# A change to a kernel

A Trainium2 kernel in Tile. Each change is traced through the code before it is run; then its result is given, and at the end why.

## The inputs

From the reference program:

~~~python
D_MODEL = 2048
BATCH = 1
SEQ = 512
DEPTH = 1
HG_HEADS = 8
HG_DK = 128
HG_DV = 128
HG_WIDTH = HG_HEADS * HG_DK
HG_CHUNK = 64
AT_HEADS = 16
AT_KV_HEADS = 4
AT_HEAD_DIM = 64
AT_GROUP = AT_HEADS // AT_KV_HEADS
AT_WIDTH = AT_HEADS * AT_HEAD_DIM
KV_WIDTH = AT_KV_HEADS * AT_HEAD_DIM
WINDOW = 128
BLOCK = 128
N_BUCKETS = 32
MAX_EXACT = N_BUCKETS // 2
MAX_DISTANCE = 128
D_FF = 4 * D_MODEL
N_BRANCH = 2
EPS = 1e-6
NEG_INF = -1e30
IN_WIDTH = 4 * HG_WIDTH + AT_WIDTH + 2 * KV_WIDTH + N_BRANCH * D_MODEL
IN_OFFSETS = (
    HG_WIDTH,
    2 * HG_WIDTH,
    3 * HG_WIDTH,
    4 * HG_WIDTH,
    4 * HG_WIDTH + AT_WIDTH,
    4 * HG_WIDTH + AT_WIDTH + KV_WIDTH,
    4 * HG_WIDTH + AT_WIDTH + 2 * KV_WIDTH,
    4 * HG_WIDTH + AT_WIDTH + 2 * KV_WIDTH + D_MODEL,
)
kernel_name = "hgrn2_swa_sink_gated_hybrid_block"
_first_inputs = setup_inputs
_narrow_inputs = setup_inputs
~~~

The reference program's inputs, by name, type and shape:

~~~text
x: float32 [1, 512, 2048]
c: float32 [1, 2048]
w_ada: float32 [1, 2048, 12288]
b_ada: float32 [1, 12288]
norm1_g: float32 [1, 2048]
norm2_g: float32 [1, 2048]
w_in: float32 [1, 2048, 9728]
hg_lb_logits: float32 [2, 1024]
hg_out_norm_g: float32 [1, 128]
q_norm_g: float32 [1, 64]
k_norm_g: float32 [1, 64]
attn_sinks: float32 [1, 16]
rel_bias_table: float32 [32, 16]
w_branch_hg: float32 [1, 1024, 2048]
w_branch_attn: float32 [1, 1024, 2048]
w_out: float32 [1, 2048, 2048]
w_ff1: float32 [1, 2048, 8192]
w_ff2: float32 [1, 8192, 2048]
~~~

## The kernel

This version passes the check below. Parts that the changes do not touch are left out, as marked.

~~~python
import math
from contextlib import ExitStack
import numpy as np
import concourse.bass as bass
import concourse.tile as tile
from concourse import mybir
from concourse._compat import with_exitstack
F32 = mybir.dt.float32
F32R = mybir.dt.float32r
AF = mybir.ActivationFunctionType
ALU = mybir.AluOpType
AX = mybir.AxisListType
PSUM = bass.MemoryType.PSUM
P = 128
T = 512
D = 2048
KT = 16
NH = 8
EPS = 1e-6
G0 = 12
HELD = (0, 2, 4, 8)
GF = 4
AHEAD = 2
PACE = 1.35
NACC = 3
NMX = 5
NADA = 12
FIRST = ("ident", "adaT")
FILL = 288
SKEW = (1, 3)
NDV = 4
SCH = ((0,), (1,), (2, 3), (4, 5), (), ())
BUFS = {"A": 32, "O": 25, "C": 16, "T": 6, "L": 5, "ada": 3, "raw": 3, "wt": 4, "B": 32, "S": 2}
WT = 7 * 2 * P
MLP = ("B", "S")
MID = ("O", "L")
class Plan:
    def __init__(self):
        self.clk = {"PE": 0.0, "DVE": 0.0, "ACT": 0.0}
        self.last = 0.0
        self.gens = []
        self.live = {}
    def op(self, eng, ns):
        now = self.clk["PE"]
        t = max(self.clk[eng], now if eng != "PE" else 0.0) + ns
        self.clk[eng] = t
        self.last = max(self.last, t + 200.0)
    def spawn(self, gen, rank=1):
        self.gens.append([rank, len(self.gens), 0.0, gen])
        self.gens.sort(key=lambda e: (e[0], e[1]))
    def drive(self, lag=2500.0):
        progress = True
        while progress:
            progress = False
            for e in list(self.gens):
                now = self.clk["PE"]
                if e[2] > now or max(self.clk["DVE"], self.clk["ACT"]) > now + (lag if e[0] < 9 else 1000.0):
                    continue
                self.last = now
# ... lines 60 to 62 left out
                except StopIteration:
                    self.gens.remove(e)
                    r = None
                progress = progress or r != "wait"
                if r != "wait":
                    break
    def until(self, cond):
        n = 0
        while not cond():
            self.drive()
            if not cond():
                self.clk["PE"] += 200.0
            n += 1
            assert n < 5000, "stuck"
@with_exitstack
def tile_block(ctx, tc, xT, cT, wada1, wada2, badaT, g1T, g2T, wg0, win, wbat, wbhg, wout, wfg, wfp, wst,
               wff2, lbT, hggT, qgT, kgT, sinks, table, ident_d, mask_d, onehot_d, neg_d, outT):
    nc = tc.nc
    pl = Plan()
    PE, G, SP = nc.tensor, nc.gpsimd, nc.sync
    fst = ctx.enter_context(tc.tile_pool(name="fst", bufs=1))
    act = ctx.enter_context(tc.tile_pool(name="act", bufs=1))
    cst = ctx.enter_context(tc.tile_pool(name="cst", bufs=1))
    tiny = ctx.enter_context(tc.tile_pool(name="tiny", bufs=1))
    psA = ctx.enter_context(tc.tile_pool(name="psA", bufs=NACC, space=PSUM))
    psM = ctx.enter_context(tc.tile_pool(name="psM", bufs=NMX, space=PSUM))
    dram = ctx.enter_context(tc.tile_pool(name="dram", bufs=1, space=bass.MemoryType.DRAM))
    cst.tile([P, FILL], F32, name="fill")
    late = ctx.enter_context(ExitStack())
    pools = {"mid": late.enter_context(tc.tile_pool(name="mid", bufs=1))}
    def home(tag):
        return pools["mlp"] if tag in MLP else pools["mid"] if tag in MID else act
    uid = [0]
    def nm(s):
        uid[0] += 1
        return f"{s}_{uid[0]}"
    def free_size(ap):
        n = 1
        for s in ap.shape[1:]:
            n *= s
        return n
    def tt(out, in0, in1, op):
        nc.vector.tensor_tensor(out=out, in0=in0, in1=in1, op=op)
        pl.op("DVE", free_size(out) * 1.04 + 70)
    def stt(out, in0, scalar, in1, op0, op1):
        nc.vector.scalar_tensor_tensor(out=out, in0=in0, scalar=scalar, in1=in1, op0=op0, op1=op1)
        pl.op("DVE", free_size(out) * 1.04 + 70)
    def ts(out, in0, s1, op0, s2=None, op1=None):
        if op1 is None:
            nc.vector.tensor_scalar(out=out, in0=in0, scalar1=s1, scalar2=None, op0=op0)
        else:
            nc.vector.tensor_scalar(out=out, in0=in0, scalar1=s1, scalar2=s2, op0=op0, op1=op1)
        pl.op("DVE", free_size(out) * 0.6 + 70)
    def vcopy(out, in_):
        nc.vector.tensor_copy(out=out, in_=in_)
        pl.op("DVE", free_size(out) * 1.04 + 70)
    tab = [None]
    SETS = {AF.Exp: 6, AF.Ln: 6, AF.Sigmoid: 2}
    def act_set(n):
        if tab[0] != n:
            if n == 6:
                nc.scalar.preload_act_table_set("natural_log_exp_and_others")
            tab[0] = n
            pl.op("ACT", 1283)
    def sact(out, in_, func, **kw):
        need = SETS.get(func)
        c = free_size(out) * 0.833 + 100 + (93 if "accum_out" in kw else 0)
        if need is not None:
            act_set(need)
        nc.scalar.activation(out=out, in_=in_, func=func, **kw)
        pl.op("ACT", c)
    def mm(out, lhsT, rhs, start=True, stop=True):
        PE.matmul(out, lhsT=lhsT, rhs=rhs, start=start, stop=stop)
        pl.op("PE", max(free_size(rhs) / 2.4, 25) * (1 if lhsT.dtype == F32R else 4))
    def tr(out, in_):
        PE.transpose(out=out, in_=in_, identity=ident)
        pl.op("PE", 107)
    def take(tag, shape=None, dt=F32, name=None):
        pl.live[tag] = pl.live.get(tag, 0) + 1
        return home(tag).tile(shape or [P, T], dt, tag=tag, bufs=BUFS[tag], name=nm(name or tag))
    def drop(tag, n=1):
        pl.live[tag] -= n
        assert pl.live[tag] >= 0, tag
    def room(tag, n=1):
        return pl.live.get(tag, 0) + n <= (NMX if tag == "mx" else BUFS[tag])
    def need(tag, n=1):
        while not room(tag, n):
            yield "wait"
    def mx():
        pl.live["mx"] = pl.live.get("mx", 0) + 1
        return psM.tile([P, T], F32, tag="mx", name=nm("mx"))
    def acc():
        return psA.tile([P, T], F32, tag="acc", name=nm("acc"))
    def small(n=4):
        return tiny.tile([P, n], F32, tag="s", bufs=8, name=nm("s"))
    def cload(name, shape, src, dt=F32):
        t = (fst if name in FIRST else cst).tile(shape, dt, name=name)
        G.dma_start(out=t, in_=src)
        return t
    c_sb = cload("c_sb", [P, KT], cT)
    x_t = []
    for kt in range(KT):
        t = take("C")
        SP.dma_start(out=t, in_=xT[:, kt, :])
        x_t.append(t)
    g1_sb = cload("g1_sb", [P, KT], g1T)
    adaT = cload("adaT", [P, 96], badaT)
# ... lines 170 to 181 left out
    mask = cst.tile([P, P], mybir.dt.uint8, name="mask")
    eps = cst.tile([P, 1], F32, name="eps")
    nc.vector.memset(eps, EPS)
    ones = cst.tile([P, P], F32, name="ones")
    nc.vector.memset(ones, 1.0)
    one = ones[:, 0:1]
    sel = cst.tile([P, 1], F32, name="sel")
# ... lines 189 to 191 left out
    bones = cst.tile([P, P], F32, name="bones")
# ... lines 193 to 195 left out
    adaq = cst.tile([P, 16, 4], F32, name="adaq")
    cdram = dram.tile([P, KT], F32, name="cdram")
    cd = cdram[:, :]
    G1 = cst.tile([P, KT], F32, name="G1")
    G2 = cst.tile([P, KT], F32, name="G2")
    c_act = cst.tile([P, KT], F32, name="c_act")
    lb = cst.tile([P, NH], F32, name="lb")
    oml = cst.tile([P, NH], F32, name="oml")
# ... lines 204 to 207 left out
    def split(src, hi, lo):
        sact(hi, src, AF.Copy)
        tt(lo, src, hi.bitcast(F32), ALU.subtract)
    def mm3(ps, whi, wlo, x, first, last):
        mm(ps, whi, x[0], first, False)
        mm(ps, whi, x[1], False, False)
        mm(ps, wlo, x[0], False, last)
    def newton(ps, s, y, w):
        stt(w, ps, EPS / s, w, ALU.add, ALU.mult)
        ts(w, w, -0.5 * s, ALU.mult, 1.5, ALU.add)
        tt(y, y, w, ALU.mult)
    def rstd_g(ps, s, y, w):
        sact(w, ps, AF.Ln, bias=eps, scale=s)
        sact(y, w, AF.Exp, scale=-0.5)
        sact(w, y, AF.Square)
        yield
        newton(ps, s, y, w)
    def run(gen):
        for _ in gen:
            pass
    items = []
    loads = []
    def add_load(src, n):
        loads.append((src, n))
        return len(loads) - 1
    def add_item(ld, c0, w, emit, pre=None, post=None, prep=None):
        items.append((ld, c0, w, emit, pre, post, prep or split_plain))
    def wt():
        return act.tile([P, WT], F32R, tag="wt", bufs=BUFS["wt"], name=nm("wt"))
    def split_plain(raw):
        t = wt()
        hi, lo = t[:, 0:T], t[:, T:2 * T]
        split(raw, hi, lo)
        return hi, lo
    def add_tile(srcs, xs, post, pre=None):
        cell = {}
        nk = 8 * len(srcs)
        for hf, src in enumerate(srcs):
            ld = add_load(src, 1024)
            for q in range(2):
                k0 = hf * 8 + q * 4
                def emit(hi, lo, k0=k0):
                    x = xs(k0 + 4)
                    if k0 == 0:
                        cell["ps"] = acc()
                    for k in range(4):
                        mm3(cell["ps"], hi[:, k * P:(k + 1) * P], lo[:, k * P:(k + 1) * P], x[k0 + k], k0 + k == 0,
                            k0 + k == nk - 1)
                        if k == 1:
                            pl.drive()
                end = k0 + 4 == nk
                add_item(ld, q * T, T, emit, pre if k0 == 0 else None, (lambda: post(cell["ps"])) if end else None)
    def ready(tiles):
        def get(k):
            pl.until(lambda: len(tiles) >= k)
            return tiles
        return get
    def halves(w, n):
        return [w[n, :, 0:1024], w[n, :, 1024:2048]]
    ahead_of = {}
# ... lines 268 to 272 left out
    def pump_loads():
        done = items[state["split"]][0] if state["split"] < len(items) else len(loads)
        while state["load"] < len(loads) and state["load"] < done + BUFS["raw"]:
            src, n = loads[state["load"]]
            if state["load"] in doubled and not room("S") and not room("T", 5):
                return
            raw = act.tile([P, n], F32, tag="raw", bufs=BUFS["raw"], name=nm("raw"))
            if state["load"] in doubled:
                n -= 2 * P
                raw = raw[:, 0:n]
                full, src = src, src[:, 0:n]
            SP.dma_start(out=raw, in_=src)
            if state["load"] in doubled:
                c = 2 * P
                tag = "S" if room("S") else "T"
                s = take(tag)
                SP.dma_start(out=s, in_=src[:, 0:2 * c])
                G.dma_start(out=s.rearrange("p (n c) -> p n c", c=c),
                            in_=full[:, None, 3 * c:4 * c].to_broadcast([P, 2, c]), accum_op=ALU.add)
                raw = (raw, s, tag)
            raws[state["load"]] = raw
            state["load"] += 1
    def pump_splits(upto):
        while state["split"] < min(upto + 1, len(items)):
            ld, c0, w, *_, prep = items[state["split"]]
            wts[state["split"]] = prep(raws[ld][:, c0:c0 + w]) if prep is split_plain else prep(*raws[ld])
            state["split"] += 1
    def step(ahead=AHEAD, drive=True):
        i = state["item"]
        state["item"] += 1
        pump_loads()
        pump_splits(i + ahead_of.get(i, ahead))
        pump_loads()
        _, _, _, emit, pre, post, _ = items[i]
        if pre:
            pre()
        emit(*wts.pop(i))
        if post:
            post()
        if todo:
            todo.pop(0)()
        if drive:
            pl.drive()
    def ada_step(a, raw, kt):
        if kt == 0:
            ts(a, raw, c_act[:, 0:1], ALU.mult)
        else:
            stt(a, raw, c_act[:, kt:kt + 1], a, ALU.mult, ALU.add)
    def ada_cols(a, ps, w):
        for j in range(4):
            mm(ps[:, j:j + 1], a[:, j * P:(j + 1) * P], w)
    def ada_acc():
        return pools["mid"].tile([P, T], F32, tag="aa", bufs=1, name=nm("aa"))
    def ada_rest():
        n = 0
        raw = []
        def fetch(n):
            while len(raw) < min(n + BUFS["ada"], 256):
                t = pools["mid"].tile([P, T], F32, tag="ada", bufs=BUFS["ada"], name=nm("ada"))
                SP.dma_start(out=t, in_=wada2[len(raw)])
                raw.append(t)
        fetch(0)
        for g in range(4):
# ... lines 336 to 353 left out
            for q in range(1, 4):
                tt(t, t, adaq[:, :, q], ALU.add)
            tt(adaT[:, d], t, adaT[:, d], ALU.add)
            yield
    h = []
    ev = {}
    def evac_to(key, tag, func):
        def post(ps):
            pl.until(lambda: room(tag))
            t = take(tag)
            sact(t, ps, func)
            ev[key] = t
        return post
    def evac_silu(key, tag):
        def post(ps):
            pl.until(lambda: room(tag))
            t = take(tag)
            sact(t, ps, AF.Sigmoid)
            tt(t, ps, t, ALU.mult)
            ev[key] = t
        return post
# ... lines 375 to 377 left out
    def start_evac(i, j, ps):
        last = j == KT // 2 - 1
        key = skeys[i]
        if i in HELD:
            if not last:
                return
            src = ps
        else:
            if j == 0:
                sums[i] = take("O")
                sact(sums[i], ps, AF.Copy)
            else:
                tt(sums[i], ps, sums[i], ALU.add)
            drop("mx")
            src = sums[i]
        if last:
            if i < len(akeys):
                if i in HELD:
                    evac_to(key, "O", AF.Copy)(src)
                else:
                    ev[key] = src
                return
            if key[0] in ("q", "g"):
                evac_silu(key, "C")(src)
            else:
                evac_to(key, "C", AF.Copy if key[0] == "v" else AF.Sigmoid)(src)
            if i in HELD[NACC:]:
                drop("mx")
            elif i not in HELD:
                drop("O")
    held = {}
    for j in range(KT // 2):
        for g in range(G0 // 2):
            if g % 2 == 0:
                ld = add_load(wg0[j, g // 2], 1024)
            def emit(hi, lo, j=j, g=g):
                for s in range(2):
                    i = 2 * g + s
                    if i not in HELD:
                        ps = mx()
                    elif j == 0:
                        ps = held[i] = acc() if i in HELD[:NACC] else mx()
                    else:
                        ps = held[i]
                    stop = i not in HELD or j == KT // 2 - 1
                    for k in range(2):
                        c = slice((2 * s + k) * P, (2 * s + k + 1) * P)
                        mm3(ps, hi[:, c], lo[:, c], h[2 * j + k], (i not in HELD or j == 0) and k == 0, stop and k == 1)
                    start_evac(i, j, ps)
            add_item(ld, (g % 2) * T, T, emit)
    n_start = len(items)
    widx = [0]
    def next_win():
        n = widx[0]
        widx[0] += 1
        return halves(win, n)
    hx = ready(h)
    for hd in range(NH):
        if hd == 2:
            for kk in akeys:
                add_tile(next_win(), hx, evac_to((1, kk), "O", AF.Copy))
        for kk in ("f", "q", "v", "g"):
            key = (kk, hd)
            if key in skeys:
                continue
            if kk == "f":
                add_tile(next_win(), hx, evac_to(key, "C", AF.Sigmoid))
            elif kk == "v":
                add_tile(next_win(), hx, evac_to(key, "C", AF.Copy))
            else:
                add_tile(next_win(), hx, evac_silu(key, "C"))
    n_mix = len(items)
    m = {}
    sig = {}
    xb = {0: [], 1: []}
    mg = []
    def gate_post(br, n):
        def post(ps):
            pl.until(lambda: room("T"))
            t = take("T")
            sact(t, ps, AF.Sigmoid)
            sig[br, n] = t
        return post
    def branch_post(br, n):
        def post(ps):
            s = sig.pop((br, n))
            if br == 0:
                pl.until(lambda: room("C"))
                m[n] = take("C")
                tt(m[n], ps, s, ALU.mult)
# ... lines 468 to 475 left out
    def split_raw(src, dst):
        for t in src:
            yield from need("O", 2)
            hi, lo = take("O", dt=F32R), take("O", dt=F32R)
            split(t, hi, lo)
            drop("O")
            dst.append((hi, lo))
            yield
    def split_hg():
        yield from split_raw(ohg, xb[1])
    def split_m():
        for n in range(KT):
            while n not in msdone:
                yield "wait"
            hi, lo = take("A", dt=F32R), take("A", dt=F32R)
            split(m[n], hi, lo)
            drop("C")
            mg.append((hi, lo))
            yield
    msdone = {}
    def gates_done(ps):
        gate_post(1, KT - 1)(ps)
        drop("A", 32)
        pl.spawn(split_m(), 0)
# ... lines 500 to 504 left out
                def post(ps, br=br, n=n - SKEW[br]):
                    branch_post(br, n)(ps)
                    if br == 1:
                        msdone[n] = True
# ... lines 509 to 512 left out
    def xload(n):
        def pre():
            xr[n] = take("T")
            SP.dma_start(out=xr[n], in_=xT[:, n, :])
        return pre
    def out_post(n):
        def post(ps):
# ... lines 520 to 531 left out
            if n == KT - 2:
                pl.until(lambda: not pl.gens)
                late.close()
                pools["mlp"] = late.enter_context(tc.tile_pool(name="mlp", bufs=1))
# ... lines 536 to 541 left out
    HALF = [slice(0, T // 2), slice(T // 2, T)]
# ... lines 543 to 545 left out
    def part(xs, c):
        return xs[0][:, c], xs[1][:, c]
    def out_part(q, c, ps):
        hi, lo = kept[q]
        for k in range(4):
            mm3(ps[:, c], hi[:, k * P:(k + 1) * P], lo[:, k * P:(k + 1) * P], part(mg[4 * q + k], c), q + k == 0,
                q + k == 6)
    def x1_half(c, ps):
        stt(x1[-1][:, c], ps[:, c], adaT[:, 47:48], sqs["x"][:, c], ALU.mult, ALU.add)
        sact(sqs["q"][:, c], x1[-1][:, c], AF.Square)
    def sum_half(c):
        mm(sqs["ps"][:, c], ones, sqs["a"][:, c], True, False)
        mm(sqs["ps"][:, c], ones, sqs["q"][:, c], False, True)
    def norm_half(c):
        run(rstd_g(sqs["ps"][:, c], 1.0 / D, sqs["r"][:, c], sqs["w"][:, c]))
    def make_h2(kt, c=slice(0, T)):
        scale_h2(kt, c)
        shift_h2(kt, c)
    def scale_h2(kt, c=slice(0, T)):
        if kt == len(h2):
            h2.append((take("A", dt=F32R), take("A", dt=F32R)))
        if kt not in bare:
            bare[kt] = take("B")
        t = bare[kt]
        stt(t[:, c], x1[kt][:, c], G2[:, kt:kt + 1], sqs["r"][:, c], ALU.mult, ALU.mult)
    def shift_h2(kt, c=slice(0, T)):
        hi, lo = part(h2[kt], c)
        t = bare[kt]
        b = adaT[:, 48 + kt:49 + kt]
        sact(hi, t[:, c], AF.Identity, bias=b)
        stt(lo, t[:, c], b, hi.bitcast(F32), ALU.add, ALU.subtract)
    def last_start():
        xload(KT - 1)()
        sqs["x"] = xr.pop(KT - 1)
        sqs["ps"] = mx()
        x1.append(take("C"))
        kept.clear()
    def last_emit(q):
        def emit(hi, lo):
            a, b = HALF
            i = state["item"]
            kept.append((hi, lo))
            pl.until(lambda: len(mg) >= 4 * q + 4)
            if q == 0:
                sqs["pa"], sqs["pb"] = acc(), acc()
            out_part(q, a, sqs["pa"])
            if q < 3:
                return
            sqs["q"] = take("T")
            x1_half(a, sqs["pa"])
            drop("A", 32)
            out_part(0, b, sqs["pb"])
            pump_splits(i)
            sum_half(a)
            sqs["r"], sqs["w"] = take("T"), take("T")
            norm_half(a)
            out_part(1, b, sqs["pb"])
            make_h2(0, a)
            pump_splits(i + 1)
            out_part(2, b, sqs["pb"])
            out_part(3, b, sqs["pb"])
            x1_half(b, sqs["pb"])
            drop("T")
            make_h2(1, a)
            kept.clear()
# ... lines 611 to 617 left out
    def first_part(kt, w, c):
        for i in range(GF):
            o = slice(i * P, (i + 1) * P)
            mm3(gf[i][:, c], w[0][:, o], w[1][:, o], part(h2[kt], c), kt == 0 and c.start == 0, kt == KT - 1)
    def first_emit(kt):
        def emit(hi, lo):
            a, b = HALF
            if kt == 0:
                gf.extend(mx() for _ in range(GF))
            if kt >= 4:
                if kt + 3 < KT:
                    scale_h2(kt + 3)
                if kt + 2 < KT:
                    shift_h2(kt + 2)
                first_part(kt, (hi, lo), slice(0, T))
                return
            kept.append((hi, lo))
            first_part(kt, kept[kt], a)
            if kt == 0:
                sum_half(b)
                drop("T", 2)
                make_h2(2, a)
                norm_half(b)
                drop("T")
                drop("mx")
            elif kt == 1:
                make_h2(3, a)
                make_h2(0, b)
                make_h2(1, b)
            elif kt == 2:
                make_h2(2, b)
                make_h2(3, b)
            else:
                for k in range(4):
                    first_part(k, kept[k], b)
                    if k < 2:
                        pump_splits(state["item"] + k)
                        scale_h2(4 + k)
                    if 0 < k < 3:
                        shift_h2(3 + k)
                    if k == 2:
                        scale_h2(6)
        return emit
    def first_post():
        drop("T")
        pl.spawn(first_evac(), 0)
    def first_evac():
        for p in gf:
            ff1_post(0)(p)
            drop("mx")
            yield
    for kt in range(KT):
        if kt % 2 == 0:
            ld = add_load(wfg[kt // 2], 1024)
        if kt in (2, 3):
            ahead_of[len(items)] = 3 - kt
        add_item(ld, (kt % 2) * T, T, first_emit(kt), None, first_post if kt == KT - 1 else None)
    NG = 64 // GF
    a_t = {g: [] for g in range(NG)}
    tb = {}
    sd = cst.tile([P, KT // 2], F32, name="sd")
    def shift_diff():
        sh = adaT[:, 48:64].rearrange("p (j c) -> p j c", c=2)
        tt(sd, sh[:, :, 0], sh[:, :, 1], ALU.subtract)
    def t_sums(j):
        a, b = HALF
        e, o = bare[2 * j], bare[2 * j + 1]
        sb = adaT[:, 49 + 2 * j:50 + 2 * j]
        x, y = take("T"), take("T")
        tt(x[:, a], e[:, b], e[:, a], ALU.subtract)
        stt(x[:, b], x[:, a], sb, o[:, b], ALU.subtract, ALU.subtract)
        stt(y[:, a], e[:, b], sd[:, j:j + 1], o[:, b], ALU.add, ALU.subtract)
        tt(y[:, b], o[:, b], o[:, a], ALU.subtract)
        tt(y[:, b], y[:, b], x[:, a], ALU.subtract)
        drop("B", 2)
        tb[j] = [x, y]
    def t_split(j):
        a, b = HALF
        x, y = tb[j]
        hi, lo = take("B", dt=F32R), take("B", dt=F32R)
        split(y, hi, lo)
        drop("T")
        z = take("B", [P, 2, T // 2], F32R)
        split(x[:, b], z[:, 0, :], z[:, 1, :])
        tb[j] = [x, (z[:, 0, :], z[:, 1, :]), (hi[:, a], lo[:, a]), (hi[:, b], lo[:, b])]
    def t_last(j):
        a, b = HALF
        hi, lo = part(h2[2 * j], b)
        split(tb[j][0][:, a], hi, lo)
        drop("T")
        tb[j][0] = (hi, lo)
    def hidden(r, g):
        hi, lo = take("B", dt=F32R), take("B", dt=F32R)
        split(r, hi, lo)
        drop("T")
        a_t[g].append((hi, lo))
    def relu2(ps):
        r = take("T")
        sact(r, ps, AF.Relu)
        sact(r, r, AF.Square)
        return r
    def ff1_post(g):
        def post(ps):
            hidden(relu2(ps), g)
        return post
    waiting = []
    def split_waiting(g):
        rs = list(waiting)
        waiting.clear()
        if rs:
            todo.append(lambda: [hidden(r, g) for r in rs])
    def ff2_post(g, n):
        def post(ps):
            stt(x1[n], ps, adaT[:, 80 + n:81 + n], x1[n], ALU.mult, ALU.add)
            if g == NG - 1:
                SP.dma_start(out=outT[n], in_=x1[n])
            if n == KT - 1:
                drop("B", 2 * GF)
                split_waiting(g + 1)
        return post
    B22, B11, B12, S1, S3, S2, S4 = range(0, WT, 2 * P)
    def split_seven(raw, s13, tag):
        hi, lo = wt(), wt()
# ... lines 741 to 753 left out
    def seven_pair(p, now):
        g = p // 2
        cell = {}
        def take_banks():
            if now:
                cell["b"] = [mx() for _ in range(4)]
            else:
                cell["b"] = [mx()] + [acc() for _ in range(3)]
        def unit(u):
            def emit(hi, lo):
                a, b = HALF
                if u == 0:
                    take_banks()
                b0, b1, b2, b3 = cell["b"]
                for kp in range(2):
                    j = 2 * u + kp
                    pl.until(lambda: len(tb.get(j, ())) == 4 and isinstance(tb[j][0], tuple))
                    e, o = h2[2 * j], h2[2 * j + 1]
                    t1, t2, t3, t4 = tb[j]
                    first, last = j == 0, j == KT // 2 - 1
                    for ps, c, w, x in ((b0, a, B11, part(e, a)), (b1, a, B12, part(o, a)), (b1, b, S2, t2),
                                        (b2, a, S3, t3), (b2, b, S1, t1), (b3, a, B22, t4), (b3, b, S4, part(o, b))):
                        w += kp * P
                        mm3(ps[:, c], hi[:, w:w + P], lo[:, w:w + P], x, first and c is a,
                            last and (c is b or ps is b0))
            return emit
        def sums1():
            b0, b1, _, _ = cell["b"]
            e1 = cell["e1"] = take("T", [P, 2, T // 2])
            e2 = cell["e2"] = take("T", [P, 2, T // 2])
            sact(e2[:, 0, :], b0[:, HALF[0]], AF.Copy)
            tt(e1, b1.rearrange("p (n c) -> p n c", n=2), e2[:, 0:1, :].to_broadcast([P, 2, T // 2]), ALU.add)
        def sums2():
            e1, e2, b2 = cell["e1"], cell["e2"], cell["b"][2].rearrange("p (n c) -> p n c", n=2)
            tt(e2, e1[:, 1:2, :].to_broadcast([P, 2, T // 2]), b2, ALU.subtract)
            tt(e1[:, 1, :], e2[:, 0, :], b2[:, 1, :], ALU.subtract)
        def sums3():
# ... lines 791 to 804 left out
            else:
                waiting.extend([r0, r1])
        def post():
            todo.extend([sums1, sums2, sums3])
# ... lines 809 to 813 left out
    def ff2_group(g):
        kept2 = {}
        def flush():
            while todo:
                todo.pop(0)()
        for n in range(KT):
# ... lines 820 to 822 left out
            def part2(n, ks):
                hi, lo, ps = kept2[n]
                for k in ks:
                    mm3(ps, hi[:, k * P:(k + 1) * P], lo[:, k * P:(k + 1) * P], a_t[g][k], k == 0, k == 3)
            def emit(hi, lo, n=n, early=early, part2=part2):
                kept2[n] = (hi, lo, mx() if n < 3 and not early or early and n == 3 else acc())
                if not early:
                    pl.until(lambda: len(a_t[g]) == GF)
                    part2(n, range(4))
                    return
                part2(n, range(2))
                if n == 0:
                    flush()
                if n == 3:
                    for m in range(4):
                        part2(m, range(2, 4))
            def post(n=n, early=early):
                for m in range(4) if early else (n,):
                    ff2_post(g, m)(kept2.pop(m)[2])
                    if m == 3 and early or m < 3 and not early:
                        drop("mx")
            if early:
                ahead_of[len(items)] = 3 - n
            elif n == KT - 1 and g < NG - 1:
                ahead_of[len(items)] = 1
            add_item(ld, (n % 2) * T, T, emit, None, post if not early or n == 3 else None)
    def tiles45(i):
        def post(ps):
            waiting.append(relu2(ps))
            if i == 1:
                rest = lambda: None
                todo.append(lambda: (t_last(0), t_last(1)))
                for j in range(2, KT // 2):
                    if j == 6:
                        todo.extend([rest] * (16 - len(todo)))
                    if j > 5:
                        todo.append(lambda j=j: (t_sums(j), t_split(j), t_last(j)))
                    else:
                        todo.extend([lambda j=j: (t_sums(j), t_split(j)), lambda j=j: t_last(j), rest])
        return post
    for i in range(2):
        add_tile(halves(wfp, i), ready(h2), tiles45(i), (lambda: todo.extend(
            [shift_diff, lambda: t_sums(0), lambda: t_split(0), lambda: t_sums(1), lambda: t_split(1)])) if i == 1 else None)
    ff2_group(0)
    for g in range(1, NG):
# ... lines 868 to 871 left out
    def make_lb():
        mxl = small(8)
        tt(mxl, lbl[:, 0, :], lbl[:, 1, :], ALU.max)
        d = tiny.tile([P, 2, NH], F32, tag="s16", bufs=1, name=nm("s16"))
        for r in range(2):
            tt(d[:, r, :], lbl[:, r, :], mxl, ALU.subtract)
        sact(d, d, AF.Exp)
        den = small(8)
        tt(den, d[:, 0, :], d[:, 1, :], ALU.add)
        nc.vector.reciprocal(out=den, in_=den)
        tt(lb, d[:, 0, :], den, ALU.mult)
        ts(oml, lb, -1.0, ALU.mult, 1.0, ALU.add)
        ts(qg_sb, qg_sb, 0.125, ALU.mult)
    rv = dram.tile([16, 383], F32, name="rv")
    rap = rv[:, :]
    def bias_rows():
        psb = mx()
        mm(psb[0:16, 0:383], tab_sb, oneh)
        tt(negc, psb[0:16, 0:383], negc, ALU.add)
        drop("mx")
        G.dma_start(out=rv, in_=negc)
        drop("T", 2)
    def startup():
        nf = [0]
        raw = {}
        def prefetch(n):
            while nf[0] < min(n, 8 * KT):
                j, kt = divmod(nf[0], KT)
                raw[j, kt] = take("O")
                SP.dma_start(out=raw[j, kt], in_=wada1[j, kt])
                nf[0] += 1
        prefetch(NADA)
        ps = mx()
        for kt in range(KT):
            sq = take("T")
            sact(sq, x_t[kt], AF.Square)
            if kt % 2 == 0:
                sq0 = sq
            else:
                tt(sq, sq0, sq, ALU.add)
                mm(ps, ones, sq, kt == 1, kt == KT - 1)
                drop("T", 2)
        c32 = take("L", [P, KT, 32])
        vcopy(c32, c_act[:, :, None].to_broadcast([P, KT, 32]))
        r1, w = take("T"), take("T")
        run(rstd_g(ps, 1.0 / D, r1, w))
        drop("T")
        drop("mx")
        for kt in range(2):
            tt(x_t[kt], x_t[kt], r1, ALU.mult)
        make_lb()
        cell = {}
        def ada_round(j, r):
            nd = NDV if j else 0
            if r == 0:
                cell["ps"] = mx()
                if nd:
                    cell["a"] = ada_acc()
            ps = cell["ps"]
            for g in range(4):
                kt = 4 * r + g
                if kt < nd:
                    ada_step(cell["a"], raw.pop((j, kt)), kt)
                else:
                    mm(ps[32 * g:32 * g + 32, :], c32[:, kt, :], raw.pop((j, kt)), 4 * r == nd, r == 3)
                drop("O")
            prefetch(KT * j + 4 * r + 4 + NADA)
            if r == 3:
                cell["s"] = take("L")
                if nd:
                    stt(cell["s"], ps, sel, cell["a"], ALU.mult, ALU.add)
                else:
                    sact(cell["s"], ps, AF.Copy)
                drop("mx")
        def ada_end(j):
            cell["ps"] = mx()
            ada_cols(cell["s"], cell["ps"], one if NDV and j else sel)
            drop("L")
        def make_h(j):
            c0 = 2 * j
            ps = cell["ps"]
            tt(adaT[:, 16 + c0:18 + c0], ps[:, 2:4], adaT[:, 16 + c0:18 + c0], ALU.add)
            tt(adaT[:, c0:c0 + 2], ps[:, 0:2], adaT[:, c0:c0 + 2], ALU.add)
            drop("mx")
            stt(G1[:, c0:c0 + 2], adaT[:, 16 + c0:18 + c0], 1.0, g1_sb[:, c0:c0 + 2], ALU.add, ALU.mult)
            for kt in (c0, c0 + 1):
                t, s, b = x_t[kt], G1[:, kt:kt + 1], adaT[:, kt:kt + 1]
                hi, lo = take("A", dt=F32R), take("A", dt=F32R)
                if j == 0:
                    sact(hi, t, AF.Identity, scale=s, bias=b)
                    ts(t, t, s, ALU.mult, b, ALU.add)
                    tt(lo, t, hi.bitcast(F32), ALU.subtract)
                else:
                    stt(t, t, s, r1, ALU.mult, ALU.mult)
                    sact(hi, t, AF.Identity, bias=b)
                    stt(lo, t, b, hi.bitcast(F32), ALU.add, ALU.subtract)
                drop("C")
                h.append((hi, lo))
        for r in range(4):
            ada_round(0, r)
            if r == 0:
                pump_loads()
            if r == 2:
                bias_rows()
        pump_splits(1)
        ada_end(0)
        make_h(0)
        for j in range(8):
            if j == 6:
                mask_load()
            for g in range(G0 // 2):
                step(2, drive=False)
                if j < 7:
                    for r in SCH[g]:
                        if r < 4:
                            ada_round(j + 1, r)
                        elif r == 4:
                            ada_end(j + 1)
                        else:
                            make_h(j + 1)
        drop("T")
        drop("L")
    oat = []
    def k_norm(raw):
        yield from need("L", 3)
        yield from need("mx")
# ... lines 998 to 1000 left out
        p2 = mx()
        mm(p2, bones, sq)
        yield
        yield from rstd_g(p2, 1.0 / 64, y, sq)
        drop("mx")
        stt(raw, raw, kg_sb, y, ALU.mult, ALU.mult)
        drop("L", 2)
    def q_rstd(tiles, out):
# ... lines 1009 to 1012 left out
        for t in tiles:
            sqs4.append(take("L"))
            sact(sqs4[-1], t, AF.Square)
            ts(t, t, qg_sb, ALU.mult)
        yield
        for j in range(4):
            mm(p2[32 * j:32 * j + 32, :], bones[:, ::4], sqs4[j])
        drop("L", 4)
        yield
        yield from need("L")
        sq = take("L")
        sact(sq, p2, AF.Copy)
        drop("mx")
        yield
# ... lines 1027 to 1032 left out
        v, y, w = (tiny.tile([P, 32], F32, tag="q32", bufs=3, name=nm("q32")) for _ in range(3))
        ts(v.rearrange("p (n j) -> p n j", j=8), p2.rearrange("p (n j) -> p n j", j=P)[:, :, ::16], 1.0 / 64, ALU.mult,
           EPS, ALU.add)
        drop("mx")
        yield
        sact(y, v, AF.Ln)
        sact(y, y, AF.Exp, scale=-0.5)
# ... lines 1040 to 1045 left out
    def att_unit(c, n, i, st):
        qn, kn, vn, rq, bias, o = st["q"], st["k"], st["vn"], st["rq"][0], st["bias"], st["o"]
# ... lines 1048 to 1074 left out
        for j in range(4):
            L = ls[j // 2][:, j % 2, 0:w]
# ... lines 1077 to 1080 left out
        for j in range(4):
            L = ls[j // 2][:, j % 2, 0:w]
# ... lines 1083 to 1120 left out
        bias = []
# ... lines 1122 to 1128 left out
        def v_nat():
            yield from need("mx")
            pst = mx()
            for n in range(4):
                tr(pst[:, n * P:(n + 1) * P], vT[:, n * P:(n + 1) * P])
            yield
            sact(vT.rearrange("p (n c) -> p n c", c=P), pst.rearrange("p (n c) -> p n c", c=P), AF.Copy)
            drop("mx")
        def part(g):
            yield from g
            fin.append(1)
# ... lines 1140 to 1149 left out
        def unit(n, i):
            yield from att_unit(c, n, i, st)
            st["done"] += 1
# ... lines 1153 to 1163 left out
    def mask_load():
        hgc["m"] = take("L", [P, P], mybir.dt.uint32)
        G.dma_start(out=hgc["m"], in_=mask_d)
    def hg_consts():
        vcopy(mask, hgc["m"])
        drop("L")
        hgc["rmask"] = take("C")
        nc.vector.memset(hgc["rmask"], 1.0)
        nc.vector.memset(hgc["rmask"].rearrange("p (n c) -> p n c", c=64)[:, :, 0:1], 0.0)
        hgc["smz"] = take("C", [P, 4, P])
        nc.vector.memset(hgc["smz"], 0.0)
        hgc["kez"] = take("C", [P, 8, 64])
        nc.vector.memset(hgc["kez"], 0.0)
        hgc["kfree"] = hgc["sfree"] = 0
    def chunks(t):
        return t.rearrange("p (n c) -> p n c", c=64)
    def hgrn(hd):
        def wait(k):
            while (k, hd) not in ev:
                yield "wait"
# ... lines 1184 to 1194 left out
        sact(f2, f2, AF.Ln, scale=2.0 ** 64)
# ... lines 1196 to 1209 left out
        sact(bm, bm, AF.Exp, scale=-1.0)
        sact(bl, bl, AF.Exp, scale=-1.0)
# ... lines 1212 to 1306 left out
        sact(y, y, AF.Exp, scale=-0.5)
# ... lines 1308 to 1322 left out
        t = take("O")
        stt(t, po, hgg_sb, ev["g", hd], ALU.mult, ALU.mult)
        drop("mx")
        drop("C")
        ohg.append(t)
        if hd == NH - 1:
            drop("C", 3)
    ctx.enter_context(tc.manual_schedule())
    startup()
    assert state["item"] == n_start
# ... lines 1333 to 1338 left out
    pl.spawn(ada_rest(), 9)
    while state["item"] < len(items):
        if state["item"] == n_mix:
            pl.until(lambda: len(oat) == 8)
        step()
_HQ, _HF, _HI, _HG, _AQ, _AK, _AV, _GH, _GA = 0, 1024, 2048, 3072, 4096, 5120, 5376, 5632, 7680
def _aq_cols(c, j):
    a, b = _AQ + (8 * c + j) * 64, _AQ + (8 * c + 4 + j) * 64
    return list(range(a, a + 64)) + list(range(b, b + 64))
def _bucket(dist):
    n = np.maximum(dist, 0)
    nf = np.maximum(n, 1).astype(np.float32)
    large = 16 + (np.log(nf / np.float32(16)) / np.float32(math.log(8.0)) * np.float32(16)).astype(np.int32)
    return np.where(n < 16, n, np.minimum(large, 31))
def kernel(**inputs):
    import concourse.bacc as _bacc
    import concourse.tile as _tile
    from concourse.bass_utils import run_bass_kernel_spmd as _run
    I = {k: np.asarray(v) for k, v in inputs.items()}
    cc = np.ascontiguousarray
    def kxn(w):
        k, n = w.shape
        return cc(w.reshape(k // P, P, n // P, P).transpose(2, 1, 0, 3).reshape(n // P, P, k))
    def chans(v):
        return cc(v.reshape(-1, P).T)
    w_ada = I["w_ada"][0]
    a1 = cc(w_ada[:, 0:4096].reshape(KT, P, 2, 8, 256).transpose(3, 0, 1, 2, 4).reshape(8, KT, P, 512))
    a2 = cc(w_ada[:, 4096:].reshape(KT, 4, 32, 4, 16, P).transpose(3, 1, 4, 5, 2, 0).reshape(256, P, T))
    w_in = I["w_in"][0]
    r = lambda a, n=P: list(range(a, a + n))
    att = [[r(_AK + 128 * c), r(_AV + 128 * c)] + [_aq_cols(c, j) for j in range(4)] for c in range(2)]
    tiles = list(att[0])
    for hd in range(NH):
        if hd == 2:
            tiles += att[1]
        tiles += [r(o + 128 * hd) for o in (_HF, _HQ, _HI, _HG)]
    tiles += [r(_GA + 128 * n) for n in range(KT)] + [r(_GH + 128 * n) for n in range(KT)]
    wg0 = cc(w_in[:, sum(tiles[:G0], [])].reshape(8, 2, P, G0 // 4, 4, P).transpose(0, 3, 2, 4, 1, 5)
             .reshape(8, G0 // 4, P, 1024))
    win = kxn(w_in[:, sum(tiles[G0:], [])])
    rows = []
    for c in range(2):
        for j in range(4):
            rows += [q - _AQ for q in _aq_cols(c, j)]
    wbat = kxn(I["w_branch_attn"][0][rows])
    wbhg = kxn(I["w_branch_hg"][0])
    wout = kxn(I["w_out"][0])
    w1 = I["w_ff1"][0]
    wfp = kxn(w1[:, GF * P:6 * P])
    blk = w1.reshape(4, 2, 2, P, 32, 2, P)[:, :, :, :, 3:]
    wst = cc(np.stack([blk[:, :, c, :, :, r] for r, c in ((1, 1), (0, 0), (0, 1), (1, 0))])
             .transpose(4, 1, 3, 0, 2, 5).reshape(29, 4, P, 1024))
    wfg = cc(w1[:, :GF * P].reshape(8, 2, P, GF * P).transpose(0, 2, 1, 3).reshape(8, P, 2 * GF * P))
    wff2 = cc(I["w_ff2"][0].reshape(16, 4, P, 8, 2, P).transpose(0, 3, 2, 4, 1, 5).reshape(16, 8, P, 1024))
    u = np.arange(383)
    dist = u - 127
    valid = (dist >= 0) & (dist < 128)
    onehot = (np.arange(32)[:, None] == _bucket(np.where(valid, dist, 0))[None, :]).astype(np.float32)
    neg = np.where(valid, np.float32(0), np.float32(-1e30))[None, :].repeat(16, 0).astype(np.float32)
    s_i, c_i = np.arange(P)[:, None], np.arange(P)[None, :]
    mask = ((s_i // 64 == c_i // 64) & (s_i <= c_i)).astype(np.uint32)
    arrays = {
        "xT": cc(I["x"][0].T.reshape(KT, P, T).transpose(1, 0, 2)),
        "cT": chans(I["c"][0]),
        "wada1": a1, "wada2": a2,
        "badaT": chans(I["b_ada"][0]),
        "g1T": chans(I["norm1_g"][0]), "g2T": chans(I["norm2_g"][0]),
        "wg0": wg0, "win": win, "wbat": wbat, "wbhg": wbhg, "wout": wout, "wfg": wfg, "wfp": wfp, "wst": wst, "wff2": wff2,
        "lbT": cc(I["hg_lb_logits"].reshape(2, NH, P).transpose(2, 0, 1)),
        "hggT": cc(I["hg_out_norm_g"].reshape(P, 1)),
        "qgT": cc(np.tile(I["q_norm_g"][0], 2).reshape(P, 1)),
        "kgT": cc(np.tile(I["k_norm_g"][0], 2).reshape(P, 1)),
        "sinks": cc(I["attn_sinks"]),
        "table": cc(I["rel_bias_table"]),
        "ident": np.eye(P, dtype=np.float32),
        "mask": mask, "onehot": onehot, "neg": neg,
    }
    nc = _bacc.Bacc("TRN2", target_bir_lowering=False, num_devices=1, dynamic_dma_scratch_size=1024)
    args = [nc.dram_tensor(n, a.shape, mybir.dt.from_np(a.dtype), kind="ExternalInput").ap() for n, a in arrays.items()]
    args.append(nc.dram_tensor("outT", (KT, P, T), F32, kind="ExternalOutput").ap())
    with _tile.TileContext(nc) as tc:
        tile_block(tc, *args)
    r = _run(nc, [arrays], core_ids=[0])
    y = r.results[0]["outT"]
    return cc(np.asarray(y).reshape(D, T).T.reshape(1, T, D))
~~~

## The check

Each version is built for the chip and then run in the instruction-level simulator with its race detector on. The run must end, and the outputs must be finite and agree with the reference within bounds. A version can fail by a data race, a semaphore race, a deadlock, NaN or inf, wrong values, a read of memory that it has not written, or a refusal by the build. The simulator fills memory that was never written with NaN and refuses most reads of bytes that still belong to an earlier tile. Tile gives a tile its slot at its first write; tiles of one tag take their slots in the order in which the code first writes them, while other ready work may be reordered; a deadlock over slots is found when the kernel is built.

## Change 1, to the kernel above

~~~diff
--- before.py
+++ after.py
@@ -75,7 +75,7 @@
             n += 1
             assert n < 5000, "stuck"
 @with_exitstack
-def tile_block(ctx, tc, xT, cT, wada1, wada2, badaT, g1T, g2T, wg0, win, wbat, wbhg, wout, wfg, wfp, wst,
+def tile_block(ctx, tc, xT, cT, wada0, wada1, wada2, badaT, g1T, g2T, wg0, win, wbat, wbhg, wout, wfg, wfp, wst,
                wff2, lbT, hggT, qgT, kgT, sinks, table, ident_d, mask_d, onehot_d, neg_d, outT):
     nc = tc.nc
     pl = Plan()
@@ -406,24 +406,41 @@
             elif i not in HELD:
                 drop("O")
     held = {}
+    second = []
+    begun = []
     for j in range(KT // 2):
         for g in range(G0 // 2):
             if g % 2 == 0:
                 ld = add_load(wg0[j, g // 2], 1024)
-            def emit(hi, lo, j=j, g=g):
-                for s in range(2):
-                    i = 2 * g + s
-                    if i not in HELD:
-                        ps = mx()
-                    elif j == 0:
-                        ps = held[i] = acc() if i in HELD[:NACC] else mx()
-                    else:
-                        ps = held[i]
-                    stop = i not in HELD or j == KT // 2 - 1
+            def bank(i, j):
+                if i not in HELD:
+                    return mx()
+                if j == 0:
+                    held[i] = acc() if i in HELD[:NACC] else mx()
+                return held[i]
+            def one_product(ps, w, i, j, k):
+                c = slice((2 * (i % 2) + k) * P, (2 * (i % 2) + k + 1) * P)
+                mm3(ps, w[0][:, c], w[1][:, c], h[2 * j + k], (i not in HELD or j == 0) and k == 0,
+                    (i not in HELD or j == KT // 2 - 1) and k == 1)
+            def emit(hi, lo, j=j, g=g, bank=bank, one_product=one_product):
+                if j == 0 and g < 3:
+                    for i in (2 * g, 2 * g + 1):
+                        begun.append((i, bank(i, j), (hi, lo)))
+                        one_product(*begun[-1][1:], i, j, 0)
+                    if g < 2:
+                        return
+                    second.pop()()
+                    for i, ps, w in begun:
+                        one_product(ps, w, i, j, 1)
+                        start_evac(i, j, ps)
+                    return
+                for i in (2 * g, 2 * g + 1):
+                    ps = bank(i, j)
                     for k in range(2):
-                        c = slice((2 * s + k) * P, (2 * s + k + 1) * P)
-                        mm3(ps, hi[:, c], lo[:, c], h[2 * j + k], (i not in HELD or j == 0) and k == 0, stop and k == 1)
+                        one_product(ps, (hi, lo), i, j, k)
                     start_evac(i, j, ps)
+            if j == 0 and g in (1, 2):
+                ahead_of[len(items)] = 3 - g
             add_item(ld, (g % 2) * T, T, emit)
     n_start = len(items)
     widx = [0]
@@ -892,7 +909,7 @@
         G.dma_start(out=rv, in_=negc)
         drop("T", 2)
     def startup():
-        nf = [0]
+        nf = [KT]
         raw = {}
         def prefetch(n):
             while nf[0] < min(n, 8 * KT):
@@ -900,7 +917,14 @@
                 raw[j, kt] = take("O")
                 SP.dma_start(out=raw[j, kt], in_=wada1[j, kt])
                 nf[0] += 1
-        prefetch(NADA)
+        def fetch0(n):
+            while nf0[0] < min(n, KT):
+                i = nf0[0]
+                raw0.append(take("O"))
+                SP.dma_start(out=raw0[i], in_=wada0[i])
+                nf0[0] += 1
+        nf0, raw0 = [0], []
+        fetch0(NADA)
         ps = mx()
         for kt in range(KT):
             sq = take("T")
@@ -922,11 +946,10 @@
         make_lb()
         cell = {}
         def ada_round(j, r):
-            nd = NDV if j else 0
+            nd = NDV
             if r == 0:
                 cell["ps"] = mx()
-                if nd:
-                    cell["a"] = ada_acc()
+                cell["a"] = ada_acc()
             ps = cell["ps"]
             for g in range(4):
                 kt = 4 * r + g
@@ -938,14 +961,11 @@
             prefetch(KT * j + 4 * r + 4 + NADA)
             if r == 3:
                 cell["s"] = take("L")
-                if nd:
-                    stt(cell["s"], ps, sel, cell["a"], ALU.mult, ALU.add)
-                else:
-                    sact(cell["s"], ps, AF.Copy)
+                stt(cell["s"], ps, sel, cell["a"], ALU.mult, ALU.add)
                 drop("mx")
         def ada_end(j):
             cell["ps"] = mx()
-            ada_cols(cell["s"], cell["ps"], one if NDV and j else sel)
+            ada_cols(cell["s"], cell["ps"], one)
             drop("L")
         def make_h(j):
             c0 = 2 * j
@@ -957,25 +977,48 @@
             for kt in (c0, c0 + 1):
                 t, s, b = x_t[kt], G1[:, kt:kt + 1], adaT[:, kt:kt + 1]
                 hi, lo = take("A", dt=F32R), take("A", dt=F32R)
-                if j == 0:
-                    sact(hi, t, AF.Identity, scale=s, bias=b)
-                    ts(t, t, s, ALU.mult, b, ALU.add)
-                    tt(lo, t, hi.bitcast(F32), ALU.subtract)
-                else:
-                    stt(t, t, s, r1, ALU.mult, ALU.mult)
-                    sact(hi, t, AF.Identity, bias=b)
-                    stt(lo, t, b, hi.bitcast(F32), ALU.add, ALU.subtract)
+                stt(t, t, s, r1, ALU.mult, ALU.mult)
+                sact(hi, t, AF.Identity, bias=b)
+                stt(lo, t, b, hi.bitcast(F32), ALU.add, ALU.subtract)
                 drop("C")
                 h.append((hi, lo))
-        for r in range(4):
-            ada_round(0, r)
-            if r == 0:
-                pump_loads()
-            if r == 2:
-                bias_rows()
-        pump_splits(1)
-        ada_end(0)
-        make_h(0)
+        def first_chunk(s):
+            ps = mx()
+            for i in range(KT // 2):
+                for u in range(2):
+                    kt, t = 2 * i + u, raw0[KT // 2 * s + i]
+                    mm(ps[32 * (kt % 4):32 * (kt % 4) + 32, 0:256], c32[:, kt, :], t[:, 256 * u:256 * u + 256], kt < 4,
+                       kt > KT - 5)
+                drop("O")
+                fetch0(KT // 2 * s + i + 1 + NADA)
+                if nf0[0] == KT:
+                    prefetch(KT + max(0, KT // 2 * s + i + 1 + NADA - KT))
+                if s == 0 and i == 1:
+                    pump_loads()
+                if s == 0 and i == 6:
+                    pump_splits(2)
+                if s == 1 and i == 3:
+                    bias_rows()
+            t = take("L")
+            sact(t[:, 0:256], ps[:, 0:256], AF.Copy)
+            drop("mx")
+            cs = mx()
+            for j in range(2):
+                mm(cs[:, j:j + 1], t[:, j * P:(j + 1) * P], sel)
+            drop("L")
+            tt(adaT[:, 16 + s:17 + s], cs[:, 1:2], adaT[:, 16 + s:17 + s], ALU.add)
+            tt(adaT[:, s:s + 1], cs[:, 0:1], adaT[:, s:s + 1], ALU.add)
+            drop("mx")
+            stt(G1[:, s:s + 1], adaT[:, 16 + s:17 + s], 1.0, g1_sb[:, s:s + 1], ALU.add, ALU.mult)
+            x, g, b = x_t[s], G1[:, s:s + 1], adaT[:, s:s + 1]
+            hi, lo = take("A", dt=F32R), take("A", dt=F32R)
+            sact(hi, x, AF.Identity, scale=g, bias=b)
+            ts(x, x, g, ALU.mult, b, ALU.add)
+            tt(lo, x, hi.bitcast(F32), ALU.subtract)
+            drop("C")
+            h.append((hi, lo))
+        first_chunk(0)
+        second.append(lambda: first_chunk(1))
         for j in range(8):
             if j == 6:
                 mask_load()
@@ -1363,6 +1406,7 @@
         return cc(v.reshape(-1, P).T)
     w_ada = I["w_ada"][0]
     a1 = cc(w_ada[:, 0:4096].reshape(KT, P, 2, 8, 256).transpose(3, 0, 1, 2, 4).reshape(8, KT, P, 512))
+    a0 = cc(w_ada[:, 0:4096].reshape(8, 2, P, 2, KT, P)[:, :, :, :, :2].transpose(4, 0, 2, 1, 3, 5).reshape(KT, P, 512))
     a2 = cc(w_ada[:, 4096:].reshape(KT, 4, 32, 4, 16, P).transpose(3, 1, 4, 5, 2, 0).reshape(256, P, T))
     w_in = I["w_in"][0]
     r = lambda a, n=P: list(range(a, a + n))
@@ -1400,7 +1444,7 @@
     arrays = {
         "xT": cc(I["x"][0].T.reshape(KT, P, T).transpose(1, 0, 2)),
         "cT": chans(I["c"][0]),
-        "wada1": a1, "wada2": a2,
+        "wada0": a0, "wada1": a1, "wada2": a2,
         "badaT": chans(I["b_ada"][0]),
         "g1T": chans(I["norm1_g"][0]), "g2T": chans(I["norm2_g"][0]),
         "wg0": wg0, "win": win, "wbat": wbat, "wbhg": wbhg, "wout": wout, "wfg": wfg, "wfp": wfp, "wst": wst, "wff2": wff2,
~~~

### Trace

1. The diff, in order.
 - The signature gains `wada0`.
 - The start items at j=0, g<3 put their k=0 products in `begun`. Item 2 then runs `second.pop()()`, the k=1 products and `start_evac`. Tags: `mx`, `acc`, `wt`, and `O` in `start_evac`.
 - `ahead_of` gets 2 for item 1 and 1 for item 2.
 - `nf` starts at `KT`. `fetch0` loads 16 tiles of `wada0` into tag `O`.
 - `ada_round`, `ada_end` and `make_h` lose their j=0 cases.
 - `first_chunk(s)` replaces round 0. Tags: `mx` twice, `L`, `A`, `O`. It now holds the calls to `pump_loads`, `pump_splits(2)` and `bias_rows`.
 - The host builds `a0` and adds it to `arrays`.

2. Does `a0` hold what `first_chunk` reads? The reshape (8, 2, P, 2, KT, P), cut to two column chunks and transposed by (4,0,2,1,3,5), gives (s, i, p, u, half, col). Tile 8s+i therefore holds row block 2i+u at columns 256u, shift half first. The code reads `t[:, 256*u:256*u+256]` with `c32[:, kt, :]`, kt=2i+u. `cs[:, 0:1]` goes to `adaT[:, s]` and `cs[:, 1:2]` to `adaT[:, 16+s]`. Both orders agree, and `arrays` matches the signature order.

3. Flags inside `first_chunk`. Its matmuls write quadrant kt%4. kt=0..3 carry start, one per quadrant, and kt=12..15 carry stop. By the Trainium skill's PSUM page, a start clears bits over the bank and only the quadrants written, so kt=1 does not clear quadrant 0's bits. All 128 partitions of columns 0:256 are written before the `sact` copy. `sel` then folds them as before.

4. Is a value used before it exists? `one_product(..., 0)` uses `h[0]`, appended by `first_chunk(0)`. The k=1 products use `h[1]`, appended by `first_chunk(1)` just before that loop. `x_t[0]` and `x_t[1]` were multiplied by `r1` before, so omitting `r1` in `first_chunk` is right. Chunks from j=1 on use `r1` in `make_h`.

5. Tag `O`, 25 slots.
 - `fetch0(12)` takes 12.
 - In `first_chunk(0)`, i=0..3 raise the fetched total to 16, and i=7 gives `prefetch(20)`, the four tiles (1,0..3). Live: 8+4=12.
 - `ada_round(1,0)` pops those four, then `prefetch(32)` takes 12. Live: 20.
 - `ada_round(1,1)` drops 4 and takes 4: still 20.
 - `first_chunk(1)` drops 8, and its prefetch targets (at most 28) are already passed. Live: 12.
 - Sums for i=1, 3, 5 add 3. The later state is 12 plus at most 8 sums. This fits.

6. Tag `wt`, 4 slots. `pump_splits(2)` makes items 0, 1, 2. Item 1 with ahead 2 reaches item 3, the fourth slot. Item 2 with ahead 1 also reaches item 3. Item 3 splits 4 and 5 after the last k=1 products of items 0 to 2 are coded. Raw loads 0 and 1 were issued by `pump_loads` at i=1. Closed by those counts.

7. Tags `T` and `L`. `bias_rows` only drops its two `T` tiles later. No step up to item 2 takes a `T`, and `r1` is the other one held. `L` holds `c32` and the chunk's `t`, with `cell["s"]` coming later: below 5. Where `negc` was taken is in left-out lines.

8. `psA` has 3 banks: i=0, 2, 4 take all three and keep them, as `HELD[:NACC]` intends.

9. `psM` has `NMX = 5` banks. First writes in code order from item 0:
 - item 0: i=1, `mx`. Live 1.
 - `ada_round(1,0)`: calls `mx()` for `cell["ps"]`, but kt=0..3 < 4 are all `ada_step`, so nothing is written there yet.
 - item 1: i=3, `mx`. Live 2.
 - `ada_round(1,1)`: kt=4..7 write `cell["ps"]`. Live 3.
 - item 2: i=5, `mx`. Live 4.
 - `first_chunk(1)`: its `ps` is written at i=0. Live 5.
 - at i==3, `if s == 1 and i == 3: bias_rows()` runs `psb = mx()` and `mm(psb[0:16, 0:383], tab_sb, oneh)`. This is the sixth.

10. Can any of the five be free by then? i=1, 3, 5 are read only in `start_evac`, after `second.pop()()` returns, and their k=1 products need `h[1]`, the result of this same call. `cell["ps"]` needs rounds 2 and 3, called after item 2's step. The chunk's `ps` needs its matmuls for i=4..7 and then the `sact` copy, all coded after `psb`. So every release lies behind the `psb` matmul on TensorE.

11. Does something close this? `mx()` only counts; neither `room` nor `need` is asked. The old code called `bias_rows` in `ada_round(0, 2)`, with only that round's bank open. If ready work could pass the blocked matmul, the chunk's i=4..7 products would finish, `ps` would be copied out and `psb` would get its bank. But the body runs under `tc.manual_schedule()`, and the `Plan`, with its `room` checks before tiles are taken, is built around the coded order. The Trainium skill states that matmuls start and complete in program order and that only weight loads are pulled ahead, so once the order is fixed nothing passes `psb`.

12. The later `cs = mx()` comes after `drop("mx")`: i=1, 3, 5, `cell["ps"]` and `cs` make five, which would fit. After item 2, i=8 is held beside one round bank and one passing bank, also within five. Only `psb` exceeds the count.

13. Weighing: data layout, flags, `O`, `wt` and `acc` all close. The one fault found is the sixth `mx` bank, wanted while five are open whose releases all stand later on TensorE. In coded order this is a cycle over slots, which the build would report. The remaining doubt is whether the scheduler may move the chunk's last products ahead of `psb`. The forecast is a deadlock at build.

Verdict before the run: it deadlocks (chance of passing: 30 in 100).

### Result

The version deadlocked.

~~~text
DeadlockException: Deadlock detected!
Tile mx_101_407 (needed by I-408, InstMatmult from kernel.py::135) is waiting for a slot of tag 'mx' of pool 'psM' (bufs=5); all of that tag's slots are held by mx_100_398, mx_75_331, mx_76_335, mx_93_374, mx_99_394.
If the tiles on a line above must be live at the same time, raise bufs= for their tag or give some of them another tag.
  line 1463, in kernel: with _tile.TileContext(nc) as tc:
~~~

## Trying a fix

Steps 9 to 11 found it: mx_101_407, wanted by I-408, is `psb`; the holders are items i=1, 3, 5 (mx_75_331, mx_93_374, mx_99_394), `cell["ps"]` (mx_76_335) and the chunk's `ps` (mx_100_398). `bias_rows` must run before those banks open, so it moves into `first_chunk(0)`.

~~~diff
--- before.py
+++ after.py
@@ -998,5 +998,5 @@
                 if s == 0 and i == 6:
                     pump_splits(2)
-                if s == 1 and i == 3:
+                if s == 0 and i == 5:
                     bias_rows()
             t = take("L")
~~~

During `first_chunk(0)` only its own `ps` is open, so `psb` is the second of five banks. The two `T` tiles are released earlier. In `first_chunk(1)` the peak stays at five, with `cs` taking the place of `ps`. The arrays, flags and other tags traced closed. The remaining risk is a fault in the interleaved start items that the deadlock hid, or left-out loads behind `negc`; it seems small. Chance of passing: 88 in 100.

The patched version passed the check.

The run confirms that the coded order now fits five `mx` banks, though the patched version was not run on a chip. The patch cures the fault by reordering alone. It gives up the placement of `bias_rows` in the second chunk. "`bias_rows` must run before those banks open" is too strong: after item 2's step, `start_evac` has released three of them, so a call there fits the bank count too.

## Why change 1 failed

The deciding rule is the slot count in the code: `mx()` counts but never asks `room`, and under `tc.manual_schedule()` a tile beyond `NMX = 5` waits for a release that may be coded behind it. Before the change, `startup` called `bias_rows` between `ada_round(0, 2)` and `ada_round(0, 3)`, with only the bank in `cell["ps"]` open and no start item begun.

On a chip. The build stops while the instructions are being ordered, so no program exists and nothing reaches a chip.

The trace in hindsight. The forecast was right, and for the real cause. Steps 9 and 10 decided it and hold: five banks open, and every release behind the `psb` matmul. The doubt left in steps 11 and 13, whether the chunk's products for i=4..7 could pass the blocked matmul, is settled by the build's deadlock. Step 11 misplaces the old call: `bias_rows` was not called in `ada_round(0, 2)` but in the loop of `startup`, right after that round. The count of one open bank there is still right.

The patched version keeps the layout, the flags and the order of the `O`, `wt` and `acc` tiles, and it passed, which supports their closings in steps 2 to 6 and 8. Step 7 left open where `negc` was taken, as those lines are left out; the patch only releases its tile earlier.

To carry over. When a change postpones the evacuation of PSUM tiles and runs other work in between, list in code order every tile of that tag still open at each new `mx()`, including a bank opened by an interleaved round, and compare the count with `bufs`.
